# A change to a kernel

A Trainium2 kernel in raw Bass. Each change is traced through the code before it is run; then its result is given, and at the end why.

## The inputs

From the reference program:

~~~python
D_MODEL = 1024
BATCH = 1
SEQ = 1024
DEPTH = 1
DEC_BATCH = 8
DEC_SEQ = 8
PAST_LEN = 1024
PAGE_SIZE = 128
HEAD_DIM = 64
RWKV_HEADS = 4
RWKV_W = RWKV_HEADS * HEAD_DIM
W_LORA = 32
A_LORA = 32
G_LORA = 64
RWKV_PROJ = 3 * RWKV_W + W_LORA + A_LORA + G_LORA
GN_EPS = 64e-5
GMLP_GROUPS = 4
GMLP_W = GMLP_GROUPS * HEAD_DIM
CHUNK = 128
LN_EPS = 1e-5
SB_HEADS = 8
SB_W = SB_HEADS * HEAD_DIM
Q_BLOCK = 128
SB_BIAS_INIT = -6.0
D_MIX = RWKV_W + GMLP_W + SB_W
P_TOTAL = RWKV_PROJ + 2 * GMLP_W + 3 * SB_W
N_GROUPS = 4
EXPERTS_PER_GROUP = 4
N_EXPERTS = N_GROUPS * EXPERTS_PER_GROUP
TOP_K = 2
D_EXPERT = 256
N_MOD = 6
RMS_EPS = 1e-6
kernel_name = "hymba_rwkv7_gmlp_stickbreak_hmoe_step"
~~~

The reference program's inputs, by name, type and shape:

~~~text
x_prompt: float32 [1, 1024, 1024]
x_sample: float32 [8, 8, 1024]
cache_k: float32 [1, 80, 128, 8, 64]
cache_v: float32 [1, 80, 128, 8, 64]
page_table: int32 [8, 8]
state_rwkv: float32 [1, 8, 4, 64, 64]
state_rwkv_shift: float32 [1, 8, 896]
c_prompt: float32 [1, 1024]
c_sample: float32 [8, 1024]
norm1_g: float32 [1, 1024]
norm2_g: float32 [1, 1024]
w_mod: float32 [1, 1024, 6144]
b_mod: float32 [1, 6144]
w_in: float32 [1, 1024, 2944]
rwkv_mu: float32 [1, 896]
rwkv_w0: float32 [1, 256]
rwkv_w_up: float32 [1, 32, 256]
rwkv_a0: float32 [1, 256]
rwkv_a_up: float32 [1, 32, 256]
rwkv_g_up: float32 [1, 64, 256]
rwkv_k_k: float32 [1, 256]
rwkv_k_a: float32 [1, 256]
rwkv_r_k: float32 [1, 4, 64]
rwkv_ln_g: float32 [1, 256]
rwkv_ln_b: float32 [1, 256]
gmlp_ln_g: float32 [1, 256]
gmlp_ln_b: float32 [1, 256]
gmlp_ws: float32 [1, 4, 128, 128]
gmlp_bs: float32 [1, 4, 128]
sb_bias: float32 [1, 8]
w_out: float32 [1, 1024, 1024]
router_g_w: float32 [1, 1024, 4]
router_g_b: float32 [1, 4]
router_e_w: float32 [1, 1024, 16]
router_e_b: float32 [1, 16]
exp_wg: float32 [1, 16, 1024, 256]
exp_wu: float32 [1, 16, 1024, 256]
exp_wd: float32 [1, 16, 256, 1024]
final_g: float32 [1024]
~~~

## The kernel

This version passes the check below. Parts that the changes do not touch are left out, as marked.

~~~python
from contextlib import ExitStack
import numpy as np
import concourse.bass as bass
from concourse import mybir
F32 = mybir.dt.float32
I32 = mybir.dt.int32
U32 = mybir.dt.uint32
ALU = mybir.AluOpType
ACT = mybir.ActivationFunctionType
AXX = mybir.AxisListType.X
P = 128
D = 1024
KT = D // P
SEQ, SB, ST = 1024, 8, 8
NS = SB * ST
TOK = SEQ + NS
NT = SEQ // P
COLS = ((0, 512), (512, 1024), (1024, TOK))
HD = 64
RW, RH = 256, 4
RPROJ = 896
RF = RPROJ // P
# ... lines 23 to 34 left out
def each(eng, n, body, unroll=2):
    full = n // unroll
    if full > 1:
        with eng.Fori(0, full) as i:
            for u in range(unroll):
                body(i * unroll + u, u, i)
    else:
        for t in range(full * unroll):
            body(t, t % unroll, t // unroll)
    for t in range(full * unroll, n):
        body(t, t % unroll, t // unroll)
# ... lines 46 to 63 left out
class Phase:
# ... lines 65 to 76 left out
    def ps(self, name, shape, dt=F32):
        return self.ctx.enter_context(self.nc.psum_tensor(f"{self.name}_{name}", shape, dt))
# ... lines 79 to 83 left out
def constants(nc, ph, keep):
    ident, head_ones, neg_from, neg_ones = (keep[k] for k in ("ident", "head_ones", "neg_from", "neg_ones"))
# ... lines 86 to 89 left out
        for at, half in enumerate((0, HD)):
# ... lines 91 to 105 left out
MOD_COLS, MOD_M = 512, 32
# ... lines 107 to 111 left out
def load_mod_sampled(eng, dst, mod_rows, what, loaded):
    for b in range(SB):
        eng.dma_start(dst[b * ST:(b + 1) * ST, :],
                      mod_rows[b:b + 1, what * D:(what + 1) * D].to_broadcast([ST, D])).then_inc(loaded, 16)
def front(nc, T, keep):
    hT, v_sb, v_g, R, c_T, ident = (keep[x_] for x_ in ("hT", "v_sb", "v_g", "R", "c_T", "ident"))
    MR, RING, QUADS = SB + 1, 4, P // MOD_M
    w_view = T["w_mod"].rearrange("(k p) n -> p k n", p=P)
# ... lines 120 to 123 left out
    with Phase(nc, "fr") as ph:
# ... lines 125 to 128 left out
        rows = ph.sb("sums", [P, MOD_COLS])
        gain_T, shift_T = ph.sb("gain_T", [P, KT, MR]), ph.sb("shift_T", [P, KT, MR])
        ss, ms, rt, rstd = (ph.sb(x_, [P, NT + 1]) for x_ in ("ss", "ms", "rt", "rstd"))
        ps_c, ps_mod = ph.ps("ps_c", [P, KT + 1, MR]), ph.ps("ps_mod", [P, MOD_COLS])
        ps_T, big = ph.ps("ps_T", [P, MOD_COLS // P, QUADS, MOD_M]), ph.ps("big", [P, 2, 1024])
        build, built = constants(nc, ph, keep)
        names = ("c_loaded bias_loaded silu_done c_turned cT_zeroed cT_ready sq_done ms_done rt_done rstd_done scaled turned "
                 "h_kept mod_step rows_kept mod_turned mod_ready h_by_dve h_by_act s_scaled s_ready v_done vg_kept vs_kept")
        s = {x_: ph.sem(x_) for x_ in names.split()}
        x_loaded = [ph.sem(f"x_loaded{n}") for n in range(NT + 1)]
        w_loaded = [ph.sem(f"w_loaded{u}") for u in range(RING)]
        wv_loaded = ph.sem("wv_loaded")
        def x_of(n):
            return R[0:rows_of(n), n, 0:D] if n < RF else x_own[0:rows_of(n), n - RF, :]
        def ps_h(n):
            return big[:, n % 2, :].rearrange("p (k t) -> p k t", k=KT)
        with nc.Block() as block:
            @block.sync
            def _(sp):
# ... lines 148 to 154 left out
                for k in range(KT):
# ... lines 156 to 158 left out
                    sp.dma_start(w[:, k % RING, :], w_view[:, k, 0:QUADS * MOD_COLS]).then_inc(w_loaded[k % RING], 16)
                for lo, hi, at in ((0, GW, OG + GW), (GW, GW + SBW, OQ + 2 * SBW)):
                    sp.dma_start(wv[:, :, lo:hi], columns[:, :, at:at + hi - lo]).then_inc(wv_loaded, 16)
                sp.wait_ge(s["turned"], 2)
                for x_ in range(2):
                    sp.dma_start(R[:, x_, 0:KT // 2 * GW].rearrange("p (k c) -> p k c", c=GW),
# ... lines 165 to 169 left out
            def _(pool):
                build(pool)
                h_s = hT[:, :, SEQ:TOK].rearrange("p k (b t) -> p k b t", b=SB)
                pool.wait_ge(s["h_kept"], NT + 1)
                pool.wait_ge(s["mod_ready"], 2)
                for k in range(KT):
                    last = nc.gpsimd.tensor_tensor(h_s[:, k, :, :], h_s[:, k, :, :], bc(gain_T[:, k, 0:SB], 2, ST), ALU.mult)
                last.then_inc(s["s_scaled"], 1)
                pool.wait_ge(s["s_scaled"], 1)
                for k in range(KT):
                    last = nc.gpsimd.tensor_tensor(h_s[:, k, :, :], h_s[:, k, :, :], bc(shift_T[:, k, 0:SB], 2, ST), ALU.add)
                last.then_inc(s["s_ready"], 1)
            @block.scalar
            def _(act):
# ... lines 184 to 200 left out
                for half in range(2):
                    for k in range(BY_DVE, KT):
                        at = slice(half * 512, half * 512 + 512)
                        nc.scalar.activation(hT[:, k, at], hT[:, k, at], ACT.Identity, scale=gain_T[:, k, SB:MR],
                                             bias=shift_T[:, k, SB:MR]).then_inc(s["h_by_act"], 1)
                for n in range(NT + 1):
                    m = rows_of(n)
                    act.wait_ge(s["v_done"], n + 1)
                    nc.scalar.activation(v_g[0:m, n, :], big[0:m, n % 2, 0:GW], ACT.Copy).then_inc(s["vg_kept"], 1)
            @block.tensor
            def _(pe):
                pe.wait_ge(built, 10)
                pe.wait_ge(s["silu_done"], 1)
                for k in range(KT):
                    nc.tensor.transpose(ps_c[:, k, :], c_act[:, k * P:(k + 1) * P], ident[0:MR, 0:MR])
                nc.tensor.transpose(ps_c[:, KT, 0:KT], g_rows[:, :], ident[0:KT, 0:KT]).then_inc(s["c_turned"], 1)
# ... lines 217 to 220 left out
                def turn(n):
# ... lines 222 to 225 left out
                    for k in range(KT):
                        last = nc.tensor.transpose(ps_h(n)[:, k, 0:m], x_of(n)[:, k * P:(k + 1) * P], ident[0:m, 0:m])
                    last.then_inc(s["turned"], 1)
                def modulate(k):
                    pe.wait_ge(w_loaded[k % RING], 16 * (k // RING + 1))
# ... lines 231 to 239 left out
                pe.wait_ge(s["rows_kept"], 1)
                for c in range(MOD_COLS // P):
                    last = nc.tensor.transpose(ps_T[:, c, :, :].rearrange("p j m -> p (j m)"), rows[:, c * P:(c + 1) * P], ident[:, :])
                last.then_inc(s["mod_turned"], 1)
                pe.wait_ge(wv_loaded, 32)
                for n in range(NT + 1):
# ... lines 246 to 254 left out
                    for col, lo, hi in ((0, 0, GW), (512, GW, GW + SBW)):
                        for k in range(KT):
                            last = nc.tensor.matmul(big[0:m, n % 2, col:col + hi - lo], hT[:, k, n * P:n * P + m], wv[:, k, lo:hi],
# ... lines 258 to 260 left out
            def _(dve):
# ... lines 262 to 264 left out
                nc.vector.tensor_copy(c_T[:, :, 0:MR], ps_c[:, 0:KT, :]).then_inc(s["cT_ready"], 1)
                nc.vector.tensor_copy(g_T[:, :], ps_c[:, KT, 0:KT]).then_inc(s["cT_ready"], 1)
# ... lines 267 to 275 left out
                def keep_h(n):
                    m = rows_of(n)
                    dve.wait_ge(s["turned"], n + 1)
                    nc.vector.tensor_copy(hT[:, :, n * P:n * P + m], ps_h(n)[:, :, 0:m]).then_inc(s["h_kept"], 1)
# ... lines 280 to 284 left out
                dve.wait_ge(s["mod_step"], KT)
                nc.vector.tensor_copy(rows[:, :], ps_mod[:, :]).then_inc(s["rows_kept"], 1)
                dve.wait_ge(s["mod_turned"], 1)
                def of_chunks(t, what):
                    return t[:, :, :].rearrange("p (j c) m -> p j c m", j=2), ps_T[:, :, 2 * what:2 * what + 2, 0:MR].rearrange("p c j m -> p j c m")
                (shift, shift_ps), (gain, scale_ps) = of_chunks(shift_T, 0), of_chunks(gain_T, 1)
                for j in range(2):
                    last = nc.vector.tensor_copy(shift[:, j], shift_ps[:, j])
                last.then_inc(s["mod_ready"], 1)
                for j in range(2):
                    last = nc.vector.scalar_tensor_tensor(gain[:, j], scale_ps[:, j], 1.0,
                                                          bc(g_T[:, j * KT // 2:(j + 1) * KT // 2], 2, MR), ALU.add, ALU.mult)
                last.then_inc(s["mod_ready"], 1)
                dve.wait_ge(s["mod_ready"], 2)
                dve.wait_ge(s["h_kept"], NT + 1)
                for half in range(2):
                    for k in range(BY_DVE):
                        at = slice(half * 512, half * 512 + 512)
                        nc.vector.tensor_scalar(hT[:, k, at], hT[:, k, at], gain_T[:, k, SB:MR], shift_T[:, k, SB:MR],
                                                ALU.mult, ALU.add).then_inc(s["h_by_dve"], 1)
                for n in range(NT + 1):
                    m = rows_of(n)
                    dve.wait_ge(s["v_done"], n + 1)
                    nc.vector.tensor_copy(v_sb[0:m, n, :], big[0:m, n % 2, 512:1024]).then_inc(s["vs_kept"], 1)
BUILT = 2 * (2 * 4 + 1 + 4 + 1 + 4)
NORM_STEPS = 9
STAGED = 10
LN_STEPS = 20
CLIP = 20.0
STEPS = 21
# ... lines 315 to 320 stand in the diff
        diff = ph.sb("diff", [P, 2, TOK])
# ... lines 322 to 329 stand in the diff
             "mixed", "lasts_kept", "lasts_turned", "rows_kept", "stored"))
        w_loaded = [ph.sem(f"w_loaded{u}") for u in range(2)]
# ... lines 332 to 409 stand in the diff
    def step(ins):
        count[0] += 1
        ins.then_inc(built, 1)
        pool.wait_ge(built, count[0])
    def select(ap, op, base, pattern, mult):
        step(nc.gpsimd.affine_select(out=ap, in_=ap, compare_op=op, fill=0.0, base=base, pattern=pattern,
                                     channel_multiplier=mult))
    for h in range(2):
        rows = slice(h * HD, h * HD + HD)
        for m in masks.values():
            step(nc.gpsimd.memset(m[rows, :, :], 1.0))
            select(m[rows, 0, :], ALU.is_gt, 0, [[-1, C]], 1)
            select(m[rows, 1, :], ALU.is_gt, 0, [[1, C]], -1)
            select(m[rows, 2, :], ALU.is_ge, 0, [[1, C]], -1)
        step(nc.gpsimd.memset(own[rows, :], 1.0))
        for ap, pattern in ((masks["s"][rows, :, :], [[0, 3], [-ST, SB], [0, ST]]), (own[rows, :], [[-ST, SB]])):
            select(ap, ALU.is_ge, 0, pattern, 1)
            select(ap, ALU.is_ge, ST - 1, [[-x_, n_] for x_, n_ in pattern], -1)
        step(nc.gpsimd.tensor_copy(I2[rows, :], ident[rows, rows]))
        for x_ in "ps":
            step(nc.gpsimd.memset(blocks[x_][rows, :, :, :], 0.0))
            step(nc.gpsimd.tensor_copy(blocks[x_][rows, :, h, :], masks[x_][rows, 0:2, :]))
    assert count[0] == BUILT
def rwkv_prepare(nc, T, keep, mod_rows):
    c_T = keep["c_T"]
    MR, QUADS, RING = SB + 1, P // MOD_M, 4
    WIDES = 6 * D // MOD_WIDE - 1
    SPLIT = (range(0, 3), range(3, 6), range(6, KT))
    w_view = T["w_mod"].rearrange("(k p) n -> p k n", p=P)
    R, B, ends, head_ones, gates, bonus = (keep[x_] for x_ in ("R", "B", "ends", "head_ones", "rwkv_g", "bonus"))
    with Phase(nc, "rq") as ph:
        t_w, t_a, t_l, t_k, t_e, t_x, t_y = (ph.sb(x_, [P, TOK])[:, :] for x_ in ("t_w", "t_a", "t_l", "t_k", "t_e", "t_x", "t_y"))
        inside = ph.sb("inside", [P, TOK])
        up = ph.sb("up", [P, RW])
        gd = ph.sb("gd", [P, TOK])
# ... lines 445 to 447 left out
        ps_mod = ph.ps("ps_mod", [P, WIDES, MOD_COLS])
# ... lines 449 to 451 left out
        ps_w, ps_a = ph.ps("ps_w", [P, 1536]), ph.ps("ps_a", [P, 1536])
# ... lines 453 to 456 left out
        with nc.Block() as block:
            @block.sync
            def _(sp):
# ... lines 460 to 470 left out
                def load(i):
                    k, wide = i % KT, i // KT + 1
                    if i >= RING:
                        sp.wait_ge(mod_step, i - RING + 1)
                    sp.dma_start(w_mod[:, i % RING, :], w_view[:, k, wide * MOD_WIDE:(wide + 1) * MOD_WIDE]).then_inc(mod_loaded[i % RING], 16)
# ... lines 476 to 480 left out
                for i in range(WIDES * KT):
                    if i % KT == 0:
                        load_bias(i // KT)
                    load(i)
# ... lines 485 to 488 left out
            def _(pool):
                chunk_masks(nc, pool, keep, masks_built)
            @block.tensor
            def _(pe):
                def up_project(ps, rows, f, done):
                    for lo, hi in COLS:
                        last = nc.tensor.matmul(ps[:, lo:hi], up[rows, f * P:(f + 1) * P], gd[rows, lo:hi],
                                                start=True, stop=True)
                    last.then_inc(done, 1)
                def modulate(wide, part):
                    if part == 0:
# ... lines 500 to 504 left out
                    for k in SPLIT[part]:
# ... lines 506 to 511 left out
                def head_sum(ps, of, done):
                    for lo, hi in COLS:
                        last = nc.tensor.matmul(ps[:, lo:hi], head_ones[:, :], of[:, lo:hi], start=True, stop=True)
# ... lines 515 to 536 left out
            def _(act):
                act.wait_ge(loaded, 16 * 8)
                nc.scalar.activation(gd[0:32, :], R[0:32, 6, :], ACT.Tanh).then_inc(lora_in, 1)
                nc.scalar.activation(gd[64:P, :], R[64:P, 6, :], ACT.Sigmoid).then_inc(lora_in, 1)
                nc.scalar.activation(gd[32:64, :], R[32:64, 6, :], ACT.Copy).then_inc(lora_in, 1)
                for f in range(2):
# ... lines 543 to 545 left out
                    nc.scalar.activation(t_w, ps_w[:, 0:TOK], ACT.Sigmoid, bias=cols["w0"][:, f:f + 1]).then_inc(w_sig, 1)
                    act.wait_ge(a_up, f + 1)
                    nc.scalar.activation(t_a, ps_a[:, 0:TOK], ACT.Sigmoid, bias=cols["a0"][:, f:f + 1]).then_inc(a_sig, 1)
                    nc.scalar.activation(t_k, R[:, 2 + f, :], ACT.Square, scale=cols["k_k"][:, f:f + 1]).then_inc(squared, 1)
# ... lines 550 to 557 left out
                    nc.scalar.activation(gates[:, f, :], ps_w[:, 0:TOK], ACT.Copy).then_inc(g_kept, 1)
                    act.wait_ge(mod_step, (f + 1) * KT)
                    nc.scalar.activation(mod_sum[:, f, :], ps_mod[:, f, :], ACT.Copy).then_inc(mod_kept, 1)
            @block.vector
            def _(dve):
                def of_ends(f):
                    return ((slice(0, SEQ), C, bc(ends[:, f, 0:NC], 2, C)),
                            (slice(SEQ, TOK), ST, bc(ends[:, f, NC:], 2, ST)))
# ... lines 566 to 572 left out
                nc.vector.memset(inside[:, 0:SEQ:C], 0.0).then_inc(const, 1)
                nc.vector.memset(inside[:, SEQ::ST], 0.0).then_inc(const, 1)
# ... lines 575 to 577 left out
                for f in range(2):
                    r, k, v = R[:, f, :], R[:, 2 + f, :], R[:, 4 + f, :]
# ... lines 580 to 586 left out
                    step(nc.vector.tensor_tensor(t_e, t_l, t_w, ALU.subtract))
                    dve.wait_ge(sums, f + 1)
                    step(nc.vector.tensor_scalar(t_y, ps_w[:, 0:TOK], 1e-24, None, ALU.max))
# ... lines 590 to 615 left out
def rwkv_chunks(nc, T, keep):
    gates, bonus = keep["rwkv_g"], keep["bonus"]
    R, B, mT, ends = keep["R"], keep["B"], keep["mT"], keep["ends"]
# ... lines 619 to 624 left out
    with Phase(nc, "rc") as ph:
        RING = 3
# ... lines 627 to 634 left out
        S = ph.sb("S", [P, 2, 2, C])
# ... lines 636 to 641 left out
        bank = [ph.ps(f"bank{x_}", [P, 512]) for x_ in range(8)]
# ... lines 643 to 654 left out
        with nc.Block() as block:
            @block.sync
            def _(sp):
                with nc.allow_non_contiguous_dma(reason="one scalar per feature"):
                    sp.dma_start(ln_g[:, :], T["rwkv_ln_g"].rearrange("a (f p) -> p (a f)", p=P)).then_inc(g["ln_loaded"], 16)
                    sp.dma_start(ln_b[:, :], T["rwkv_ln_b"].rearrange("a (f p) -> p (a f)", p=P)).then_inc(g["ln_loaded"], 16)
                for h in range(2):
                    for f in range(2):
                        sp.dma_start(Ss[HALF[h], f, :, :],
                                     T["state_rwkv"][:, 2 * f + h, :, :].rearrange("b i j -> i b j")).then_inc(g["loaded"], 16)
                sp.wait_ge(g["out_kept"], 2)
                for h in range(2):
                    for f in range(2):
                        sp.dma_start(T["S_prompt"][2 * f + h, :, :], S_out_prompt[HALF[h], f, :]).then_inc(g["stored"], 16)
                        sp.dma_start(T["S_sample"][:, 2 * f + h, :, :].rearrange("b i j -> i b j"),
                                     S_out[HALF[h], f, :, :]).then_inc(g["stored"], 16)
                sp.wait_ge(g["stored"], 8 * 16)
# ... lines 672 to 860 left out
            def _(act):
                nc.scalar.preload_act_table(ACT.Sqrt)
                act.wait_ge(g["S_turned"], 1)
                for f in range(2):
                    nc.scalar.activation(Ss[:, f, :, :].rearrange("p b i -> p (b i)"), bank[f][:, :], ACT.Copy).then_inc(g["S_ready"], 1)
# ... lines 866 to 877 left out
                def keep_y(n):
                    act.wait_ge(g["y_done"], 2 * n + 2)
                    nc.scalar.activation(mT[:, 0:2, n * P:n * P + P].rearrange("p f (c t) -> p c f t", c=2),
                                         ones(4).rearrange("p (c f) t -> p c f t", c=2), ACT.Copy).then_inc(g["y_kept"], 1)
# ... lines 882 to 908 left out
                nc.scalar.activation(mT[:, 0:2, SEQ:TOK], ones(6)[:, 0:2, :], ACT.Copy).then_inc(g["y_kept"], 1)
# ... lines 910 to 1033 left out
def gated_mlp(nc, T, keep):
    hT, mT, v_g, ident = keep["hT"], keep["mT"], keep["v_g"], keep["ident"]
    G = GG * NT
    parts = [(slice(0, P), slice(0, NT), G, 0), (slice(0, NS), slice(NT, NT + 1), GG, 1)]
    with Phase(nc, "gm") as ph:
# ... lines 1039 to 1045 left out
        mixed = ph.sb("mixed", [P, 2, TOK])
        ps_u, ps_m, ps_s = ph.ps("ps_u", [P, 1536]), ph.ps("ps_m", [P, 2, SEQ]), ph.ps("ps_s", [P, 512])
        ps_u1 = ps_m[:, :, :].rearrange("p f t -> p (f t)")
        (loaded, zeroed, masked, u_done, u_kept, gelus, squared, rooted, turned, turned_kept, did, mixes,
         stored) = (ph.sem(x_) for x_ in (
             "loaded", "zeroed", "masked", "u_done", "u_kept", "gelus", "squared", "rooted", "turned",
             "turned_kept", "did", "mixes", "stored"))
        def groups(t, part, size=None):
            rows, tiles, n, _ = part
            return t[rows, tiles, :].rearrange("p t (g c) -> p (t g) c", c=HD)
        with nc.Block() as block:
            @block.sync
            def _(sp):
                sp.dma_start(ws[:, :, :], T["gmlp_ws"].rearrange("g t s -> t g s")).then_inc(loaded, 16)
                sp.dma_start(g[:, :], T["gmlp_ln_g"].to_broadcast([P, GW])).then_inc(loaded, 16)
                sp.dma_start(b[:, :], T["gmlp_ln_b"].to_broadcast([P, GW])).then_inc(loaded, 16)
                for x_ in range(GG):
                    rows = slice(x_ % 2 * HD, x_ % 2 * HD + HD)
                    sp.dma_start(bs[rows, x_ // 2, :], T["gmlp_bs"][x_:x_ + 1, :].to_broadcast([HD, P])).then_inc(loaded, 16)
                    sp.dma_start(bs_s[rows, x_ // 2, :], T["gmlp_bs"][x_:x_ + 1, 0:ST].to_broadcast([HD, ST])).then_inc(loaded, 16)
                sp.wait_ge(zeroed, 1)
                for x_ in range(SB):
                    at = slice(x_ * ST, x_ * ST + ST)
                    sp.dma_start(ws_s[at, :, at], T["gmlp_ws"][:, 0:ST, 0:ST].rearrange("g t s -> t g s")).then_inc(loaded, 16)
                sp.wait_ge(did, LN_STEPS)
                sp.dma_start(T["g_v_sample"], v_g[0:NS, NT, :]).then_inc(stored, 16)
                sp.wait_ge(stored, 16)
            @block.gpsimd
            def _(pool):
                nc.gpsimd.memset(ws_s[:, :, :], 0.0).then_inc(zeroed, 1)
                pool.wait_ge(loaded, 16 * (3 + 2 * GG + SB))
                nc.gpsimd.affine_select(out=ws[:, :, :], in_=ws[:, :, :], compare_op=ALU.is_ge, fill=0.0, base=0,
                                        pattern=[[0, GG], [-1, P]], channel_multiplier=1).then_inc(masked, 1)
                nc.gpsimd.affine_select(out=ws_s[:, :, :], in_=ws_s[:, :, :], compare_op=ALU.is_ge, fill=0.0, base=0,
                                        pattern=[[0, GG], [-1, NS]], channel_multiplier=1).then_inc(masked, 1)
            @block.tensor
            def _(pe):
# ... lines 1083 to 1094 left out
                last.then_inc(turned, 1)
# ... lines 1096 to 1111 left out
            def _(act):
                for rows, tiles, _, _ in parts:
                    nc.scalar.activation(v_g[rows, tiles, :], v_g[rows, tiles, :], ACT.Gelu_apprx_tanh).then_inc(gelus, 1)
                for i, (rows, _, n, _) in enumerate(parts):
                    act.wait_ge(did, LN_STEPS // 2 * i + 6)
                    nc.scalar.activation(st[2][rows, i, 0:n], st[1][rows, i, 0:n], ACT.Sqrt).then_inc(rooted, 1)
                for f, ps in enumerate((ps_u, ps_u1)):
                    act.wait_ge(u_done, f + 1)
                    nc.scalar.activation(mT[:, 2 + f, :], ps[:, 0:TOK], ACT.Gelu_apprx_tanh).then_inc(u_kept, 1)
                act.wait_ge(turned, 1)
                nc.scalar.activation(wsT[:, :, :].rearrange("p g t -> p (g t)"), ps_s[:, :], ACT.Copy).then_inc(turned_kept, 1)
                nc.scalar.activation(ws_sT[:, :, :].rearrange("p g t -> p (g t)"), ps_u[0:NS, 0:GG * NS],
                                     ACT.Copy).then_inc(turned_kept, 1)
# ... lines 1125 to 1160 left out
def attention(nc, T, keep):
    hT, mT, v_sb, v_new, qs, ks = (keep[x_] for x_ in ("hT", "mT", "v_sb", "v_new", "qs", "ks"))
    ident, neg_from, neg_ones = keep["ident"], keep["neg_from"], keep["neg_ones"]
    w_view = T["w_in"].rearrange("(k p) n -> p k n", p=P)
# ... lines 1165 to 1169 left out
        for s, lo, before in zip(tiles, lows, [WT, *lows]):
# ... lines 1171 to 1175 left out
    with Phase(nc, "at") as ph:
# ... lines 1177 to 1201 left out
        with nc.Block() as block:
            @block.sync
            def _(sp):
                sp.dma_start(bias[:, :], T["sb_bias"].to_broadcast([P, SH])).then_inc(g["bias_loaded"], 16)
                def load(j, u, r):
                    wait_apart(sp, g["proj_done"], 2 * j + 2, g["passed"])
                    for x_ in range(2):
                        sp.dma_start(w[:, x_, :, :], w_view[:, :, bass.ds(j * P + (OQ + x_ * SBW), P)]).then_inc(g["w_loaded"], 16)
                    wait_apart(sp, g["k_tok_kept"], j + 2, g["passed"])
                    sp.dma_start(T["k_prompt"].rearrange("(n p) c -> p n c", p=P)[:, :, bass.ds(j * P, P)],
                                 k_tok[:, 0:NT, :]).then_inc(g["k_stored"], 16)
                    sp.dma_start(T["k_sample"][:, bass.ds(j * P, P)], k_tok[0:NS, NT, :]).then_inc(g["k_stored"], 16)
                each(sp, SH // 2, load, 1)
                sp.wait_ge(g["k_stored"], 32 + SH // 2 * 32)
                sp.wait_ge(keep["v_stored"], 32)
            @block.gpsimd
            def _(pool):
                def turn(j, u, r):
                    pool.wait_ge(g["qk_kept"], 4 * j + 4)
                    nc.gpsimd.tensor_copy(ks[:, bass.ds(j, 1), :].squeeze(1), k_s[:, :]).then_inc(g["ks_kept"], 1)
                    pool.wait_ge(g["av_done"], j * NB + 1)
                    nc.gpsimd.tensor_copy(v_pair[:, :, :], v_sb[:, 0:NT, bass.ds(j * P, P)]).then_inc(g["v_staged"], 1)
                    def mask(t, b, done):
                        lo = of(b)[2]
# ... lines 1226 to 1243 left out
            def _(pe):
                pe.sem_inc(g["proj_done"], 2)
                def turn(j, u, r):
                    pe.wait_ge(g["w_loaded"], j * 32 + 32)
# ... lines 1248 to 1258 left out
                    nc.tensor.transpose(ps_ts, k_s[:, :], ident[:, :]).then_inc(g["k_turned"], 1)
                    def scores(i):
                        run, s, lo, _, _, _ = steps[i]
# ... lines 1262 to 1282 left out
                    def values(i):
                        run, s, lo, _, first, final = steps[i]
# ... lines 1285 to 1303 left out
            def _(act):
# ... lines 1305 to 1308 left out
                def turn(j, u, r):
                    act.wait_ge(g["proj_done"], 2 * j + 3)
                    nc.scalar.activation(qk[:, 0, :], ps_q[:, 0:SEQ], ACT.Copy, scale=HD ** -0.5).then_inc(g["qk_kept"], 1)
# ... lines 1312 to 1314 left out
                    nc.scalar.activation(qk[:, 1, :], ps_k[:, 0:SEQ], ACT.Copy).then_inc(g["qk_kept"], 1)
                    act.wait_ge(g["ks_kept"], j + 1)
                    nc.scalar.activation(k_s[:, :], ps_k[:, SEQ:TOK], ACT.Copy).then_inc(g["qk_kept"], 1)
# ... lines 1318 to 1320 left out
                    nc.scalar.activation(k_tok[0:NS, NT, :], ps_ts, ACT.Copy).then_inc(g["k_tok_kept"], 1)
# ... lines 1322 to 1342 left out
            def _(dve):
                dve.sem_inc(g["run_kept"], 1)
                dve.wait_ge(g["bias_loaded"], 16)
                def turn(j, u, r):
# ... lines 1347 to 1357 left out
                    def add_up(b):
                        _, _, lo, before, first, final = of(b)
# ... lines 1360 to 1394 left out
def sampled_attention(nc, T, keep):
    mT, v_new, qs, ks = keep["mT"], keep["v_new"], keep["qs"], keep["ks"]
    ident, neg_from, neg_ones = keep["ident"], keep["neg_from"], keep["neg_ones"]
    FT, HC = SBW // P, SH * ST
    TWO = 2 * ST
# ... lines 1400 to 1403 left out
    with Phase(nc, "sa") as ph:
# ... lines 1405 to 1421 left out
        ps_n, ps_c = ph.ps("ps_n", [P, FT, SB, TWO]), ph.ps("ps_c", [P, FT, SB, TWO])
# ... lines 1423 to 1429 left out
        with nc.Block() as block:
            @block.sync
            def _(sp):
                sp.dma_start(table[:, :], T["page_table"]).then_inc(g["table_loaded"], 16)
                sp.dma_start(bias[:, :], T["sb_bias"].to_broadcast([P, SH])).then_inc(g["bias_loaded"], 16)
                sp.wait_ge(g["table_loaded"], 16)
                def load(b, u, r):
                    wait_apart(sp, g["turned"], b * NPAGE + NPAGE, g["passed"])
                    pages = [sp.value_load(table[0:1, bass.ds(b * NPAGE + n, 1)], min_val=0, max_val=79) for n in range(NPAGE)]
                    for n, page in enumerate(pages):
                        sp.dma_start(k[:, u, n, :], T["cache_k"][bass.ds(page, 1), :, :].squeeze(0)).then_inc(k_loaded[u], 16)
                    wait_apart(sp, g["values_done"], b + 1, g["passed"])
                    for n, page in enumerate(pages):
                        sp.dma_start(v[:, u, n, :], T["cache_v"][bass.ds(page, 1), :, :].squeeze(0)).then_inc(v_loaded[u], 16)
                each(sp, SB, load)
            @block.gpsimd
            def _(pool):
                nc.gpsimd.memset(mask[:, :, :], 1.0).then_inc(g["masked"], 1)
                pool.wait_ge(g["masked"], 1)
                nc.gpsimd.affine_select(out=mask[:, :, :], in_=mask[:, :, :], compare_op=ALU.is_gt, fill=0.0, base=0,
                                        pattern=[[ST, SB], [1, ST]], channel_multiplier=-1).then_inc(g["masked"], 1)
                pool.wait_ge(g["masked"], 2)
                nc.gpsimd.affine_select(out=mask[:, :, :], in_=mask[:, :, :], compare_op=ALU.is_ge, fill=0.0, base=0,
                                        pattern=[[-ST, SB], [0, ST]], channel_multiplier=1).then_inc(g["masked"], 1)
                def stage(b, u, r):
                    wait_apart(pool, g["rows_done"], 2 * b + 2, g["stage_passed"])
                    nc.gpsimd.tensor_copy(q_seq[:, u, :, :], q_all[:, bass.ds(b, 1), :, :].squeeze(1)).then_inc(g["q_staged"], 1)
                pool.wait_ge(g["masked"], 3)
                pool.wait_ge(g["q_ready"], 3)
                each(pool, SB, stage)
            @block.tensor
            def _(pe):
                pe.sem_inc(g["turned"], 2 * NPAGE)
# ... lines 1463 to 1473 left out
                nc.tensor.matmul(flat(ps_c), neg_ones[0:NS, :], flat(zn), start=True, stop=True).then_inc(g["new_cum"], 1)
# ... lines 1475 to 1480 left out
                def turn(b, u, r, half):
                    if half == 0:
                        pe.wait_ge(k_loaded[u], r * (16 * NPAGE) + 16 * NPAGE)
                    for n in range(half * HALF, (half + 1) * HALF):
# ... lines 1485 to 1487 left out
                        last.then_inc(g["turned"], 1)
# ... lines 1489 to 1510 left out
                def values(b, u, r):
                    pe.wait_ge(v_loaded[u], r * (16 * NPAGE) + 16 * NPAGE)
                    pe.wait_ge(g["rows_kept"], b + 1)
# ... lines 1514 to 1519 left out
                def turn_rows(b):
                    pe.wait_ge(g["rows_kept"], b + 2)
# ... lines 1522 to 1550 left out
            def _(act):
# ... lines 1552 to 1560 left out
                def keep_keys(b):
                    for n in range(NPAGE):
                        act.wait_ge(g["turned"], b * NPAGE + n + 1 + 2 * NPAGE)
# ... lines 1564 to 1566 left out
                        nc.scalar.activation(kt[:, half, :, at:at + P], ps_t[:, n % 2, :].rearrange("p (f s) -> p f s", f=FT),
                                             ACT.Copy).then_inc(g["kt_kept"], 1)
# ... lines 1569 to 1588 left out
            def _(dve):
# ... lines 1590 to 1598 left out
                dve.sem_inc(g["rows_kept"], 1)
# ... lines 1600 to 1602 left out
                nc.vector.tensor_copy(q2[0:HD, :, :, 0:ST], qs[0:HD, :, :].rearrange("p f (b t) -> p f b t", b=SB)).then_inc(g["q_ready"], 1)
                nc.vector.tensor_copy(q2[HD:P, :, :, ST:TWO], qs[HD:P, :, :].rearrange("p f (b t) -> p f b t", b=SB)).then_inc(g["q_ready"], 1)
# ... lines 1605 to 1655 left out
                def keep_rows(b):
                    dve.wait_ge(g["values_done"], b + 3)
                    dve.wait_ge(g["y_turned"], b + 1)
                    nc.vector.tensor_copy(y_rows[:, :], ps_y[:, 0:P]).then_inc(g["rows_kept"], 1)
                def keep_output(b):
                    dve.wait_ge(g["y_turned"], b + 2)
                    for x_ in range(2):
                        rows, at = slice(x_ * HD, x_ * HD + HD), slice(x_ * ST, (x_ + 1) * ST)
                        nc.vector.tensor_tensor(mT[rows, KT - FT:KT, bass.ds(b * ST + SEQ, ST)], ps_o[rows, :, at],
                                                y_new[rows, :, bass.ds(b, 1), at].squeeze(2), ALU.add).then_inc(g["y_kept"], 1)
# ... lines 1666 to 1687 left out
def out_project(nc, T, keep, mod_rows, h2_rows):
    mT, x1, logits, ident = keep["mT"], keep["x1"], keep["logits"], keep["ident"]
    NL = NGR + NE
    with Phase(nc, "op") as ph:
# ... lines 1692 to 1701 left out
        ps_o, ps_h, ps_l = ph.ps("ps_o", [P, 2, D]), ph.ps("ps_h", [P, KT, P]), ph.ps("ps_l", [P, NL])
# ... lines 1703 to 1705 left out
        stored = keep["h2_stored"]
        w_loaded = [ph.sem(f"w_loaded{x_}") for x_ in range(2)]
        with nc.Block() as block:
            @block.sync
            def _(sp):
                for x_ in range(2):
                    cols = slice(x_ * 512, x_ * 512 + 512)
                    sp.dma_start(w[:, :, cols], T["w_out"].rearrange("(k p) n -> p k n", p=P)[:, :, cols]).then_inc(w_loaded[x_], 16)
# ... lines 1714 to 1720 left out
                def store(n, u, r):
                    m = rows_of(n)
                    sp.wait_ge(s["h2_done"], n + 1)
                    sp.dma_start(h2_rows[bass.ds(n * P, m), :], h2[0:m, u, :]).then_inc(stored[u], 16)
                each(sp, NT + 1, store)
            @block.gpsimd
            def _(pool):
                pool.sem_inc(s["product_done"], 2)
                def stage(n, u, r):
                    m = rows_of(n)
                    pool.wait_ge(s["product_done"], n + 1)
                    nc.gpsimd.tensor_copy(m_t[:, u, :, 0:m], mT[:, :, bass.ds(n * P, m)]).then_inc(s["staged"], 1)
                each(pool, 2, stage)
                for what, dst in ((2, gate), (4, gain), (3, shift)):
                    load_mod_sampled(pool, dst["s"], mod_rows, what, s["mod_s_loaded"])
                with pool.Fori(1, NT // 2) as i:
                    for u in range(2):
                        stage(i * 2 + u, u, i)
                stage(NT, NT % 2, NT // 2)
            @block.tensor
            def _(pe):
                def product(n, u, half):
                    m, lo = rows_of(n), half * 512
# ... lines 1744 to 1746 left out
                    pe.wait_ge(w_loaded[half], 16)
# ... lines 1748 to 1752 left out
                def turn(n, u):
# ... lines 1754 to 1758 left out
                    last.then_inc(s["turned"], 1)
# ... lines 1760 to 1781 left out
            def _(act):
# ... lines 1783 to 1793 left out
                def evacuate(n, u, r):
                    m = rows_of(n)
                    act.wait_ge(s["turned"], n + 1)
                    act.wait_ge(s["routed"], n + 1)
                    nc.scalar.activation(ht[:, :, 0:m], ps_h[:, :, 0:m], ACT.Copy).then_inc(s["ht_kept"], 1)
                ahead(act, NT + 1, stats, evacuate, back_first=True)
            @block.vector
            def _(dve):
                dve.sem_inc(s["gated_done"], 2)
                for u in range(2):
                    dve.sem_inc(stored[u], 16)
# ... lines 1805 to 1813 left out
                def norm(n, u, r):
# ... lines 1815 to 1832 left out
                    dve.wait_ge(stored[u], r * 16 + 16)
# ... lines 1834 to 1849 left out
        before = ph.sb("before", [P, P])
# ... lines 1851 to 1895 left out
            def _(sp):
                sp.wait_ge(built, 6)
                sp.dma_start(slot_token.rearrange("(p t) a -> p (t a)", p=P), zeros[:, :].bitcast(U32)).then_inc(zeroed, 16)
            @block.tensor
            def _(pe):
                pe.wait_ge(built, 8)
                pe.wait_ge(did, PICKED)
                for out, w in ((ps_before, before), (ps_total, neg_ones)):
                    nc.tensor.matmul(out[:, :, :].rearrange("p n e -> p (n e)"), w[:, :],
                                     chosen[:, :, :].rearrange("p n e -> p (n e)"), start=True, stop=True).then_inc(counted, 1)
            @block.scalar
            def _(act):
                for i, (t, after) in enumerate(((gl, 6), (el, 16))):
                    act.wait_ge(did, after)
                    nc.scalar.activation(t[:, :, :], t[:, :, :], ACT.Exp).then_inc(exped, 1)
# ... lines 1911 to 1980 left out
def experts(nc, T, keep, h2_rows, slot_token, slot_rows):
    ident, unit_expert = keep["ident"], keep["expert"]
# ... lines 1983 to 1992 left out
    with Phase(nc, "ex") as ph:
# ... lines 1994 to 2006 left out
        w1_loaded, wd_loaded, gathered, stored = ([ph.sem(f"{x_}{u}") for u in range(2)] for x_ in (
            "w1_loaded", "wd_loaded", "gathered", "stored"))
        with nc.Block() as block:
            @block.sync
            def _(sp):
# ... lines 2012 to 2023 left out
                def load_w1(u, r):
                    def load(e):
                        for x_, name in enumerate(("exp_wg", "exp_wu")):
                            sp.dma_start(w1[:, u, x_, :, :],
                                         T[name][bass.ds(e, 1), :, :].squeeze(0).rearrange("(p k) f -> p k f", k=KT)).then_inc(w1_loaded[u], 16)
                    wait_apart(sp, s["gu_done"], r * 2 + u + 1, s["passed"])
                    unless_held(u, r, load, lambda: sp.sem_inc(w1_loaded[u], 32))
                def load_wd(u, r):
                    def load(e):
                        sp.dma_start(wd[:, u, :, :], T["exp_wd"][bass.ds(e, 1), :, :].squeeze(0).rearrange("(p k) d -> p k d", k=FK)
                                     ).then_inc(wd_loaded[u], 16)
                    wait_apart(sp, s["down_done"], r * 2 + u + 1, s["passed"])
                    unless_held(u, r, load, lambda: sp.sem_inc(wd_loaded[u], 16))
# ... lines 2037 to 2080 left out
                pe.sem_inc(s["turned"], 2)
# ... lines 2082 to 2197 left out
def combine(nc, T, keep, mod_rows, slot_rows):
    x1, slots, gates = keep["x1"], keep["slots"], keep["gates"]
    with Phase(nc, "cb") as ph:
# ... lines 2201 to 2208 left out
        stored = [ph.sem(f"stored{u}") for u in range(4)]
# ... lines 2210 to 2212 left out
            def _(pool):
                for n in range(NT + 1):
                    m = rows_of(n)
                    for c, rows in enumerate((rows0, rows1)):
                        nc.gpsimd.indirect_dma_start(rows[0:m, n, :], None, slot_rows, bass.IndirectOffsetOnAxis(
                            ap=slots[0:m, n * 2 + c:n * 2 + c + 1], axis=0)).then_inc(gathered[n], 16)
            @block.sync
            def _(sp):
                load_mod(sp, gate["p"], mod_rows, 5, s["loaded"])
                sp.dma_start(final[:, :], T["final_g"].to_broadcast([P, D])).then_inc(s["loaded"], 16)
                load_mod_sampled(sp, gate["s"], mod_rows, 5, s["sampled_loaded"])
                for n in range(NT + 1):
                    m = rows_of(n)
                    sp.wait_ge(s["y_done"], n + 1)
                    out = T["y_sample"] if m == NS else y_tiles[n, :, :]
                    sp.dma_start(out, y[0:m, n % 4, :]).then_inc(stored[n % 4], 16)
                for u in range(4):
                    sp.wait_ge(stored[u], 16 * len(range(u, NT + 1, 4)))
# ... lines 2231 to 2265 left out
                    nc.vector.tensor_tensor(a, a, gate[group][0:m, :], ALU.mult).then_inc(s["mixed"], 1)
# ... lines 2267 to 2288 left out
    keep = {}
# ... lines 2290 to 2300 left out
            keep["R"] = rw.sb("R", [P, RF, TOK])
# ... lines 2302 to 2306 left out
                    keep["hT"] = mix.sb("hT", [P, KT, TOK])
# ... lines 2308 to 2351 left out
    arrays, T = {}, {}
# ... lines 2353 to 2356 left out
        T[name] = nc.dram_tensor(f"in_{name}", a.shape, mybir.dt.from_np(a.dtype), kind="ExternalInput").ap()
    for name, shape, _ in OUTPUTS:
        T[name] = nc.dram_tensor(f"out_{name}", shape, F32, kind="ExternalOutput").ap()
# ... lines 2360 to 2370 left out
~~~

## The check

Each version is built for the chip and then run in the instruction-level simulator with its race detector on. The run must end, and the outputs must be finite and agree with the reference within bounds. A version can fail by a data race, a semaphore race, a deadlock, NaN or inf, wrong values, a read of memory that it has not written, or a refusal by the build. The simulator fills memory that was never written with NaN and refuses most reads of bytes that still belong to an earlier tile. The race detector takes semaphore waits and drains, with what follows from them, as order. Queue order serves between TensorE's matmuls and transposes, except in the row-tile case below; on another engine it does not order a compute instruction's write after an earlier compute instruction's read, whatever the distance. It also counts as data races, when nothing orders them, two engines on one PSUM bank and 32-partition quadrant, reads included; two matmuls from different row tiles of one tiling mode into one bank and quadrant; and two Pool instructions in which different Q7 cores both read or both write the same 16 partitions, the cores being counted from each operand's start partition. A wait on an engine's compute instruction covers its earlier compute instructions. Most reads of SBUF or PSUM bytes last written under another tensor's name are refused, padding included.

## Change 1, to the kernel above

~~~diff
--- before.py
+++ after.py
@@ -315,6 +315,7 @@
 def rwkv_project(nc, T, keep):
     hT, R = keep["hT"], keep["R"]
     w_view = T["w_in"].rearrange("(k p) n -> p k n", p=P)
+    THIRDS = ((0, 363), (363, 726), (726, TOK))
     with Phase(nc, "rp") as ph:
         w = ph.sb("w", [P, 2, KT, P])
         p_at = ph.sb("p_at", [P, 2, 1 + TOK])
@@ -322,8 +323,8 @@
         mu = ph.sb("mu", [P, RF])
         carried, carried_T = ph.sb("carried", [SB, RPROJ]), ph.sb("carried_T", [P, RF, SB])
         lasts, last_rows = ph.sb("lasts", [P, RF, SB + 1]), ph.sb("last_rows", [SB + 1, RF, P])
-        ps = ph.ps("ps", [P, 2, 1536])
-        ps_c, ps_l = ph.ps("ps_c", [P, RF, SB]), ps[0:SB + 1, 1, :]
+        ps = ph.ps("ps", [P, 2, 3, 512])
+        ps_c, ps_l = ph.ps("ps_c", [P, RF, SB]), ph.ps("ps_l", [P, 512])
         (small_loaded, zeroed, carried_turned, carried_kept, projected, p_kept, diffed, fixed, mixed, lasts_kept,
          lasts_turned, rows_kept, stored) = (ph.sem(x_) for x_ in (
              "small_loaded", "zeroed", "carried_turned", "carried_kept", "projected", "p_kept", "diffed", "fixed",
@@ -332,78 +333,97 @@
         with nc.Block() as block:
             @block.sync
             def _(sp):
+                def load(n):
+                    if n >= 2:
+                        sp.wait_ge(projected, 3 * (n - 1))
+                    sp.dma_start(w[:, n % 2, :, :], w_view[:, :, n * P:(n + 1) * P]).then_inc(w_loaded[n % 2], 16)
+                load(0)
+                load(1)
                 sp.dma_start(carried[:, :], T["state_rwkv_shift"]).then_inc(small_loaded, 16)
                 with nc.allow_non_contiguous_dma(reason="one scalar per feature"):
                     sp.dma_start(mu[:, :], T["rwkv_mu"].rearrange("a (f p) -> p (a f)", p=P)).then_inc(small_loaded, 16)
-                def load(n, u, r):
-                    sp.wait_ge(projected, n + 1)
-                    sp.dma_start(w[:, u, :, :], w_view[:, :, bass.ds(n * P, P)]).then_inc(w_loaded[u], 16)
-                each(sp, RF, load)
-                sp.wait_ge(rows_kept, 1)
+                for n in range(2, RF):
+                    load(n)
                 rows = last_rows[:, :, :].rearrange("b f p -> b (f p)")
-                sp.dma_start(T["shift_prompt"], rows[0:1, :]).then_inc(stored, 16)
-                sp.dma_start(T["shift_sample"], rows[1:SB + 1, :]).then_inc(stored, 16)
-                sp.wait_ge(stored, 32)
+                for part, (lo, hi) in enumerate(((0, 4 * P), (4 * P, RPROJ - P), (RPROJ - P, RPROJ))):
+                    sp.wait_ge(rows_kept, part + 1)
+                    sp.dma_start(T["shift_prompt"][:, lo:hi], rows[0:1, lo:hi]).then_inc(stored, 16)
+                    sp.dma_start(T["shift_sample"][:, lo:hi], rows[1:SB + 1, lo:hi]).then_inc(stored, 16)
+                sp.wait_ge(stored, 96)
             @block.tensor
             def _(pe):
-                pe.sem_inc(projected, 2)
-                pe.wait_ge(small_loaded, 32)
-                for f in range(RF):
-                    last = nc.tensor.transpose(ps_c[:, f, :], carried[:, f * P:(f + 1) * P], keep["ident"][0:SB, 0:SB])
-                last.then_inc(carried_turned, 1)
-                def project(n, u, r):
-                    pe.wait_ge(w_loaded[u], r * 16 + 16)
-                    pe.wait_ge(p_kept, n + 1)
-                    for lo, hi in COLS:
+                def turn_lasts(fs):
+                    for f in fs:
+                        pe.wait_ge(lasts_kept, f + 1)
+                        at = f % 4 * P
+                        last = nc.tensor.transpose(ps_l[0:SB + 1, at:at + P], lasts[:, f, :], keep["ident"][:, :])
+                    last.then_inc(lasts_turned, 1)
+                for n in range(RF):
+                    pe.wait_ge(w_loaded[n % 2], n // 2 * 16 + 16)
+                    for c, (lo, hi) in enumerate(THIRDS):
+                        if n >= 2:
+                            pe.wait_ge(p_kept, 3 * (n - 2) + c + 1)
                         for k in range(KT):
-                            last = nc.tensor.matmul(ps[:, u, lo:hi], w[:, u, k, :], hT[:, k, lo:hi],
+                            last = nc.tensor.matmul(ps[:, n % 2, c, 0:hi - lo], w[:, n % 2, k, :], hT[:, k, lo:hi],
                                                     start=(k == 0), stop=(k == KT - 1))
-                    last.then_inc(projected, 1)
-                each(pe, RF, project)
-                pe.wait_ge(lasts_kept, RF + 2)
-                for f in range(RF):
-                    last = nc.tensor.transpose(ps_l[:, f * P:(f + 1) * P], lasts[:, f, :], keep["ident"][:, :])
-                last.then_inc(lasts_turned, 1)
+                        last.then_inc(projected, 1)
+                    if n == 0:
+                        pe.wait_ge(small_loaded, 32)
+                        for f in range(RF):
+                            last = nc.tensor.transpose(ps_c[:, f, :], carried[:, f * P:(f + 1) * P], keep["ident"][0:SB, 0:SB])
+                        last.then_inc(carried_turned, 1)
+                    if n == 5:
+                        turn_lasts(range(0, 4))
+                pe.wait_ge(rows_kept, 1)
+                turn_lasts(range(4, RF - 1))
+                turn_lasts([RF - 1])
             @block.scalar
             def _(act):
-                act.sem_inc(p_kept, 2)
-                act.wait_ge(carried_turned, 1)
-                nc.scalar.activation(carried_T[:, :, :], ps_c[:, :, :], ACT.Copy).then_inc(carried_kept, 1)
                 act.wait_ge(zeroed, 1)
-                def evacuate(n, u, r):
-                    act.wait_ge(projected, n + 3)
-                    act.wait_ge(mixed, n + 1)
-                    act.wait_ge(lasts_kept, n + 1)
-                    nc.scalar.activation(p_at[:, u, 1:], ps[:, u, 0:TOK], ACT.Copy).then_inc(p_kept, 1)
-                each(act, RF, evacuate)
-                act.wait_ge(lasts_turned, 1)
-                nc.scalar.activation(last_rows[:, :, :].rearrange("b f p -> b (f p)"), ps_l[:, 0:RPROJ],
-                                     ACT.Copy).then_inc(rows_kept, 1)
-            @block.gpsimd
-            def _(pool):
-                pool.sem_inc(lasts_kept, 2)
-                def keep_last(n, u, r):
-                    pool.wait_ge(p_kept, n + 3)
-                    nc.gpsimd.tensor_copy(lasts[:, bass.ds(n, 1), :].squeeze(1),
-                                          p_at[:, u, SEQ:1 + TOK:ST]).then_inc(lasts_kept, 1)
-                each(pool, RF, keep_last)
+                def keep_rows(lo, hi, at):
+                    nc.scalar.activation(last_rows[:, lo:hi, :].rearrange("b f p -> b (f p)"), ps_l[0:SB + 1, at:at + (hi - lo) * P],
+                                         ACT.Copy).then_inc(rows_kept, 1)
+                for n in range(RF):
+                    for c, (lo, hi) in enumerate(THIRDS):
+                        act.wait_ge(projected, 3 * n + c + 1)
+                        if n >= 2:
+                            act.wait_ge(mixed, 3 * (n - 2) + 3)
+                            act.wait_ge(lasts_kept, n - 1)
+                        nc.scalar.activation(p_at[:, n % 2, 1 + lo:1 + hi], ps[:, n % 2, c, 0:hi - lo], ACT.Copy).then_inc(p_kept, 1)
+                    if n == 0:
+                        act.wait_ge(carried_turned, 1)
+                        nc.scalar.activation(carried_T[:, :, :], ps_c[:, :, :], ACT.Copy).then_inc(carried_kept, 1)
+                    act.wait_ge(p_kept, 3 * n + 3)
+                    nc.scalar.activation(lasts[:, n, :], p_at[:, n % 2, SEQ:1 + TOK:ST], ACT.Copy).then_inc(lasts_kept, 1)
+                    if n == 5:
+                        act.wait_ge(lasts_turned, 1)
+                        keep_rows(0, 4, 0)
+                act.wait_ge(lasts_turned, 2)
+                keep_rows(4, RF - 1, 0)
+                act.wait_ge(lasts_turned, 3)
+                keep_rows(RF - 1, RF, 2 * P)
             @block.vector
             def _(dve):
-                dve.sem_inc(mixed, 2)
                 nc.vector.memset(p_at[:, :, 0:1], 0.0).then_inc(zeroed, 1)
-                dve.wait_ge(carried_kept, 1)
-                def mix(n, u, r):
-                    dve.wait_ge(p_kept, n + 3)
-                    nc.vector.tensor_tensor(diff[:, u, :], p_at[:, u, 0:TOK], p_at[:, u, 1:],
-                                            ALU.subtract).then_inc(diffed, 1)
-                    dve.wait_ge(diffed, n + 1)
-                    nc.vector.tensor_tensor(diff[:, u, SEQ::ST], carried_T[:, bass.ds(n, 1), :].squeeze(1),
-                                            p_at[:, u, 1 + SEQ::ST], ALU.subtract).then_inc(fixed, 1)
-                    dve.wait_ge(fixed, n + 1)
-                    nc.vector.scalar_tensor_tensor(R[:, bass.ds(n, 1), :].squeeze(1), diff[:, u, :],
-                                                   mu[:, bass.ds(n, 1)], p_at[:, u, 1:],
-                                                   ALU.mult, ALU.add).then_inc(mixed, 1)
-                each(dve, RF, mix)
+                for n in range(RF):
+                    u = n % 2
+                    for c, (lo, hi) in enumerate(THIRDS):
+                        dve.wait_ge(p_kept, 3 * n + c + 1)
+                        if n >= 2:
+                            dve.wait_ge(mixed, 3 * (n - 1))
+                        nc.vector.tensor_tensor(diff[:, u, lo:hi], p_at[:, u, lo:hi], p_at[:, u, 1 + lo:1 + hi],
+                                                ALU.subtract).then_inc(diffed, 1)
+                        dve.wait_ge(diffed, 3 * n + c + 1)
+                        if c == 2:
+                            dve.wait_ge(carried_kept, 1)
+                            nc.vector.tensor_tensor(diff[:, u, SEQ::ST], carried_T[:, n, :],
+                                                    p_at[:, u, 1 + SEQ::ST], ALU.subtract).then_inc(fixed, 1)
+                            dve.wait_ge(fixed, n + 1)
+                        if c == 0:
+                            dve.wait_ge(small_loaded, 32)
+                        nc.vector.scalar_tensor_tensor(R[:, n, lo:hi], diff[:, u, lo:hi],
+                                                       mu[:, n:n + 1], p_at[:, u, 1 + lo:1 + hi],
+                                                       ALU.mult, ALU.add).then_inc(mixed, 1)
 def chunk_masks(nc, pool, keep, built):
     masks, blocks, own, I2, ident = (keep[x_] for x_ in ("masks", "blocks", "own", "I2", "ident"))
     count = [0]
~~~

### Trace

1. Hunks in order.
   - Hunk 1 adds `THIRDS` = (0,363), (363,726), (726,1088).
   - Hunk 2 makes `ps` [P,2,3,512] and gives `ps_l` its own [P,512] tensor, where it was a slice of `ps`.
   - Hunk 3, sync: weight loads are unrolled with `projected` counted in threes. The result rows leave in three parts on `rows_kept` 1, 2, 3, and `stored` goes to 96.
   - Hunk 3, tensor: 21 projection groups, with carried transposes after n=0. Lasts transposes run for 0..3 after n=5, then 4..5, then 6.
   - Hunk 3, scalar: evacuation in thirds, the `lasts` copies (formerly Pool) and three `keep_rows`. The Pool block is removed.
   - Hunk 3, vector: mixing in thirds, with `diffed` and `mixed` 3 per n and `fixed` 1 per n. All preset `sem_inc` calls are removed.

2. PSUM space. `ps` takes 2*3*512*4 = 12288 bytes, six banks. `ps_c` is 7*8*4 = 224 bytes, and `ps_l` is 2048 bytes. Could `ps_l` straddle a bank after the small `ps_c`? `front` places `ps_mod` [P,512] next to a 324-byte `ps_c` and uses both with TensorE. With `ps_c` taking one bank, the total is eight. The Trainium skill's PSUM page gives eight banks of 2 KiB per partition, so it fits exactly. A group of 363 fp32 columns takes 1452 bytes of its own bank.

3. Weight ring. `load(0)` and `load(1)` need no wait. `load(2)` waits `projected` >= 3, which is all of n=0, the last reader of slot 0. `load(6)` waits for 15, which is n=4 complete. TensorE at n=6 waits `w_loaded[0]` >= 3*16+16 = 64, the fourth load of that slot. Each slot's loads are separated by consumption, so no two DMAs share a semaphore in flight. Closed.

4. Projection against evacuation. At n=2, c=0 TensorE waits `p_kept` >= 1, at c=2 for 3; at n=6, c=2 for 15. The Scalar engine increments once per third, so each value names the read of exactly that bank. Scalar reads bank (u,c) after `projected` >= 3n+c+1. The groups use different banks, so reading one third during the next third's matmuls meets no bank conflict. At n=6, c=2 Scalar waits for 21, the last increment. Closed.

5. Carried rows. TensorE waits `small_loaded` >= 32, both small DMAs complete, before transposing `carried`. Scalar copies `ps_c` after `carried_turned`. Vector first reads `carried_T` at n=0, c=2, after `carried_kept` >= 1. `mu` is first read after `dve.wait_ge(small_loaded, 32)` at c=0. Could this form a cycle? Scalar's n=0 thirds need only `zeroed` and `projected`, and TensorE reaches the carried transposes without any later Scalar work. No cycle.

6. `p_at` edges. For c=1 Vector reads columns 363..726; column 363 was written by third 0 (1..363), and 364..726 by third 1. `p_kept` >= 3n+2 covers both. Column 0 comes from the memset; Scalar waits `zeroed` before any `p_kept` increment, so Vector's wait on `p_kept` also orders that memset. Rewriting the slot at n=2 waits `mixed` >= 3 and `lasts_kept` >= 1; at n=6, 15 and 5. These cover all readers of n-2. Closed.

7. Vector chain. At n=2, `mixed` >= 3 protects `diff[:, 0]`. `diffed` reaches 3n+c+1 before the next consumer. At c=2 the strided fix writes diff columns 1024, 1032, ..., 1080, all inside 726..1088; `fixed` >= n+1 then precedes the final operation. `diff`, `carried_T` and `p_at` slices each have eight elements. The `R` thirds are disjoint. Closed.

8. Lasts copies. `SEQ:1 + TOK:ST` is 1024, 1032, ..., 1088, nine columns, matching SB+1. Scalar waits on its own `p_kept` >= 3n+3, which orders write to read. `lasts_kept` becomes n+1, and TensorE waits f+1 for each f. Pool's removal takes its initial two increments with it, and the new thresholds no longer include them.

9. First lasts group. After n=5 TensorE transposes f=0..3 into `ps_l` columns 0..511 and `lasts_turned` becomes 1. Scalar reaches `act.wait_ge(lasts_turned, 1)` after its n=5 work, which needs only `projected` up to 18, issued earlier. TensorE's n=6 needs `p_kept` up to 15, already given. No deadlock. `pe.wait_ge(rows_kept, 1)` orders Scalar's read of all four column blocks before the bank is rewritten.

10. Second and third groups. TensorE waits `lasts_kept` >= 6, writes f=4 at 0 and f=5 at 128, and raises `lasts_turned` to 2. It goes directly to `turn_lasts([RF - 1])`, whose only wait is `pe.wait_ge(lasts_kept, f + 1)`, that is >= 7. It then writes `ps_l[0:9, 256:384]`.
   Scalar's n=6 lasts copy raises `lasts_kept` to 7. Scalar then passes `lasts_turned` >= 2 and runs `keep_rows(4, RF - 1, 0)`, reading `ps_l[0:9, 0:256]`.

11. Is that read ordered with the f=6 transpose? Read before write would need TensorE to wait `rows_kept` >= 2. It waits only for 1, satisfied by the first copy. Write before read would need `lasts_turned` >= 3 before the read; that wait comes only after it. The common predecessors, `lasts_kept` = 7 and `lasts_turned` = 2, order neither against the other. Columns are disjoint, but `ps_l` is one 2 KiB bank and both touch partitions 0..8, quadrant 0. The Trainium skill's PSUM page says a TensorE write and a ScalarE read on one bank and quadrant collide even at disjoint columns. The `lasts_kept` increment releases the transpose, and Scalar goes on to its copy right after the n=6 lasts copy, so the two can start almost together.

12. Remaining places. Parts of `last_rows` are 0:512, 512:768 and 768:896; `rows_kept` 1, 2, 3 precedes each pair of DMAs. Six DMAs give 96. The third copy reads column 2*P, where f=6 % 4 = 2 places it. Values are placed correctly, and each semaphore has one incrementing engine or fully awaited DMAs.

13. Forecast: steps 3 to 9 leave no earlier hang, unwritten read or wrong index. The first fault is the unordered pair of step 10 on the `ps_l` bank, Scalar's copy of rows 4..5 against TensorE's f=6 transpose. No wait on any schedule orders them, so the race detector should report a PSUM bank conflict.

Verdict before the run: it fails with a data race (chance of passing: 7 in 100).

### Result

The version failed with a data race.

~~~text
PsumBankConflict: PSUM bank conflict (core 0): PE WRITE(rp_ps_l) and the earlier Activation READ(rp_ps_l) both use PSUM bank 7, partitions 0-31, and nothing orders them: the earlier instruction is Activation instruction #73 and engine PE is only synchronized with Activation instructions through #72.
Prior Instruction I-1226 : ACT Activation wait:S[rp_lasts_turned]>=2 out=[dt.float32@rp_last_rows_set+512:[[896, 9], [1, 256]]] in=[dt.float32@rp_ps_l_set:[[512, 9], [1, 256]], 0, 1, 0] func=ActivationFunctionType.Copy  update:S[rp_rows_kept]++1
Current Instruction I-1131 :  PE Matmult wait:S[rp_lasts_kept]>=7 out=[dt.float32@rp_ps_l_set+256:[[512, 9], [1, 128]]] in=[dt.float32@all_ident_set:[[128, 128], [1, 128]], dt.float32@rp_lasts_set+54:[[63, 128], [1, 9]]] start_tensor_calc=True stop_tensor_calc=True is_transpose=True tile_size=(128, 32) tile_position=(0, 0)  update:S[rp_lasts_turned]++1
~~~

## Trying a fix

Step 11 found this fault: instruction #73, I-1226, is the copy of rows 4..5 from bank 7, and I-1131 is the f=6 transpose, waiting only for `rp_lasts_kept` >= 7. TensorE must wait for that copy, `rows_kept` >= 2, before its last transpose.

~~~diff
--- before.py
+++ after.py
@@ -377,4 +377,5 @@
                 pe.wait_ge(rows_kept, 1)
                 turn_lasts(range(4, RF - 1))
+                pe.wait_ge(rows_kept, 2)
                 turn_lasts([RF - 1])
             @block.scalar
~~~

The second copy gives `rows_kept` = 2 on its completion, so the f=6 transpose now follows its read of the bank. No cycle arises: the copy needs `lasts_turned` >= 2, raised before the new wait, and Scalar's n=6 work needs only earlier projections. The third copy still follows `lasts_turned` >= 3. Counts and PSUM space stay the same. The remaining risk is a later fault in this phase or in left-out lines, which seems small. Chance of passing: 93 in 100.

The patched version passed the check.

The pass confirms that `pe.wait_ge(rows_kept, 2)` orders the reported pair; the patched version was not run on a chip. The patch cures the fault and gives up the overlap of the f=6 transpose with the second copy. A bank of `ps` for the f=6 transpose and its copy would also do, as Scalar has read all of `ps` by `lasts_kept` >= 7. The forecast's "needs only earlier projections" is false: Scalar's n=6 thirds also wait `mixed` >= 15 and `lasts_kept` >= 5.

## Why change 1 failed

The rule, in the check and the PSUM page, counts bank and quadrant, not bytes. The kernel before the change made one group of seven transposes and one copy behind `act.wait_ge(lasts_turned, 1)`.

A chip could be harmed too, whenever the two accesses overlap in time (not run): the page measures a TensorE write against a ScalarE read at disjoint columns as `PSUM_COLLISION` with wrong data read.

The trace in hindsight. Steps 10 and 11 decided it: the missing `rows_kept` >= 2 and the shared bank and quadrant.

Step 9 is false in "which needs only `projected` up to 18": Scalar's n=5 thirds also wait `mixed` >= 3 * 3 + 3 = 12 and `lasts_kept` >= 4. Its conclusion stands, as Vector reaches 12 from the n=0 to n=3 thirds.

Step 2 inferred one bank for `ps_c` from `front`; bank 7 for `ps_l` in the message agrees. The pass of the patched version settles for the simulator that the projection and mixing steps, the third copy and the three parts of `last_rows` with their stores, which the patch leaves alone, hold.

To carry over. When one transpose-and-copy through a PSUM tensor is split into several groups in the same bank and 32-partition quadrant, check that each group's TensorE writes are ordered, before or after, with the copies of the other groups, even where the columns are disjoint.
